# A change to a kernel

A Trainium2 kernel in Tile. Each change is traced through the code before it is run; then its result is given, and at the end why.

## The inputs

From the reference program:

~~~python
D_MODEL = 1024
BATCH = 1
SEQ = 256
DEPTH = 2
CONV_CH = D_MODEL // 2
CONV_WIDTH = 31
SB_HEADS = 8
SB_HEAD_DIM = 64
SB_WIDTH = SB_HEADS * SB_HEAD_DIM
Q_BLOCK = 128
EV_IN = 2 * CONV_CH + 3 * SB_WIDTH
EV_OUT_IN = CONV_CH + SB_WIDTH
LRU_WIDTH = D_MODEL
LRU_BLOCKS = 8
LRU_BLOCK_SIZE = LRU_WIDTH // LRU_BLOCKS
LRU_CONV_WIDTH = 4
LRU_C = 8.0
N_GROUPS = 4
EXPERTS_PER_GROUP = 4
N_EXPERTS = N_GROUPS * EXPERTS_PER_GROUP
TOP_K = 2
GROUP_SCORE_K = 2
D_FF_EXPERT = 512
MOE_BLOCK = 128
N_EVEN = (DEPTH + 1) // 2
N_ODD = DEPTH // 2
EPS = 1e-6
HEAD_DIM = 64
D_ATTN = 512
N_ATTN_HEADS = D_ATTN // HEAD_DIM
D_SGU = 512
N_SGU_GROUPS = 4
SGU_GROUP_DIM = D_SGU // N_SGU_GROUPS
CHUNK = 128
D_MIX = D_ATTN + D_SGU
D_IN = 3 * D_ATTN + 2 * D_SGU
D_FF = 2816
DILATED_PATTERNS = ((128, 1), (512, 4), (2048, 16))
ROPE_THETA = 500000.0
ROPE_DIM = HEAD_DIM // 4
NEG_INF = -1e30
_first_inputs = second_inputs
_narrow_inputs = second_inputs
_drawn_inputs = setup_inputs
def setup_inputs(seed=0):
    out = dict(first_inputs(seed))
    for name, value in second_inputs(seed + 1).items():
        if name != "x":
            out[name + "_2"] = value
    return out
def setup_inputs(seed=0):
    import zlib
    import numpy as np
    out = dict(_drawn_inputs(seed))
    spreads = {}
    factors = {'od_rg_b': 8.0, 'od_ig_b': 3.741}
    for name, (base, spread) in spreads.items():
        noise = np.random.default_rng([zlib.crc32(name.encode()), seed]).standard_normal(out[name].shape)
        drawn = base * np.exp(spread * noise) if base else spread * noise
        out[name] = __import__('jax').numpy.asarray(drawn.astype(out[name].dtype))
    for name, factor in factors.items():
        out[name] = (out[name] * factor).astype(out[name].dtype)
    return out
~~~

## The kernel

This version passes the check below. Parts that the changes do not touch are left out, as marked.

~~~python
import math
from contextlib import ExitStack
import numpy as np
import concourse.bass as bass
import concourse.tile as tile
from concourse import mybir
from concourse._compat import with_exitstack
import concourse._compat as _compat
def _quiet(msg, *args, **kwargs):
    pass
_compat.warn_once_per_call_stack = _quiet
_compat.log.warn_once_per_call_stack = _quiet
try:
    import concourse.bass as _b
    _b.log.warn_once_per_call_stack = _quiet
except Exception:
    pass
F32 = mybir.dt.float32
F32R = mybir.dt.float32r
I32 = mybir.dt.int32
AF = mybir.ActivationFunctionType
OP = mybir.AluOpType
AX = mybir.AxisListType
PSUM = bass.MemoryType.PSUM
P = 128
T = 256
D = 1024
KD = D // P
EPS = 1e-6
NEG = -1e30
DFF = 2816
KF = DFF // P
NRAW = 9
# ... lines 34 to 67 stand in the diff
        ("ln_b", _fm(i["ev_ln_b"][0])),
        ("q_g", np.concatenate([i["ev_q_g"][0]] * 2)[:, None]),
        ("k_g", np.concatenate([i["ev_k_g"][0]] * 2)[:, None]),
        ("cv_w", np.ascontiguousarray(i["od_conv_w"][0].T.reshape(8, P, 4).transpose(1, 0, 2)).reshape(P, 32)),
        ("cv_b", _fm(i["od_conv_b"][0])),
# ... lines 73 to 79 stand in the diff
    ]
_VEC_W = [("c", 8), ("mix_g", 16), ("ffn_g", 16), ("nf1", 16), ("nmx", 16), ("nf2", 16), ("mod_b", 96),
          ("dw_w", 124), ("dw_b", 4), ("ln_g", 4), ("ln_b", 4), ("q_g", 1), ("k_g", 1), ("cv_w", 32),
          ("cv_b", 8), ("rg_b", 8), ("ig_b", 8), ("lam", 8), ("rt_w", 128), ("sgu_b", 8), ("na", 8), ("ns", 8)]
_VOFF = {}
_o = 0
for _n, _w in _VEC_W:
    _VOFF[_n] = (_o, _w)
    _o += _w
VECN = _o
def _constants():
    r = np.arange(P)
    t = np.arange(T)
    parts = []
    def add(name, a):
        parts.append((name, np.ascontiguousarray(a.reshape(P, -1), dtype=np.float32)))
    add("ident", np.eye(P))
    add("sum4", (r[:, None] % 32 == np.arange(16)[None, :]))
    add("ones_d", np.full((P, P), 1.0 / 512))
    add("head_d", (r[:, None] // 64 == r[None, :] // 64) / 64.0)
    add("ntri", -(r[:, None] >= r[None, :]).astype(np.float32))
    add("nones", -np.ones((P, P)))
    add("ones", np.ones((P, P)))
    add("before", (r[:, None] < r[None, :]).astype(np.float32))
    add("slot", np.broadcast_to(r + 1, (P, P)))
# ... lines 105 to 128 left out
def kernel_body(ctx: ExitStack, tc: tile.TileContext, a, out, stop=None, dbg=None):
    nc = tc.nc
    V, S, G, TE = nc.vector, nc.scalar, nc.gpsimd, nc.tensor
    def pool(name, bufs=1, **kw):
        return tc.tile_pool(name=name, bufs=bufs, **kw)
    def phase(name, bufs=1):
        return tc.tile_pool(name=name, bufs=bufs, reuse_waits="tile")
    cp = ctx.enter_context(pool("const"))
    raws = [(ctx.enter_context(pool("raw", NRAW)), NRAW)]
    parts_ = [(ctx.enter_context(pool("hl", NHL)), NHL)]
    turns = {}
# ... lines 140 to 147 left out
    psT = ctx.enter_context(pool("psT", 2, space=PSUM))
    bank, open_banks = {}, ctx.enter_context(ExitStack())
# ... lines 150 to 155 left out
    banks(acc=6)
# ... lines 157 to 169 left out
        nc.sync.dma_start(rbias, bass.AP(tensor=a["router_b"].tensor, offset=a["router_b"].offset,
                                         ap=[[0, P], [1, 16]]))
# ... lines 172 to 174 left out
    def cc(name):
        o, w = _COFF[name]
        return cst[:, o:o + w]
    ident = cc("ident")
# ... lines 179 to 183 left out
    V.memset(epst, EPS)
    def shaped(t_, shape):
        n = int(np.prod(shape[1:]))
        v = t_[:, :n]
        if len(shape) == 3:
            v = v.rearrange("p (a b) -> p a b", b=shape[2])
        elif len(shape) == 4:
            v = v.rearrange("p (a b c) -> p a b c", b=shape[2], c=shape[3])
        return v
    def acc(shape=(P, 512), dt=F32, tag="acc"):
        return shaped(bank[tag].tile([P, 512], dt, name=tag, tag=tag), shape)
    def tpb(shape=(P, 512), dt=F32):
        return shaped(psT.tile([P, 512], dt, name="tp", tag="tp"), shape)
    def tok(t):
        return slice(t * P, (t + 1) * P)
    def half(h):
        return slice(h * 512, (h + 1) * 512)
    def load(ap):
# ... lines 202 to 207 stand in the diff
        with after(begin):
            S.activation(H, src, AF.Copy)
        with after(then):
            eng.tensor_tensor(L, src, H.bitcast(F32), op=OP.subtract)
    turn_of = [0]
    def loadw(ap, pool_every=0, lead=(), begin=None, then=None):
        w = load(ap)
        n, b = ap.shape[1] // 2, ap.shape[2]
        parts = []
        for i in range(2):
            H, L = [shaped(v, (P, n, b)) for v in turn_in(parts_, ("wH", "wL"))]
            turn_of[0] += 1
            split(H, L, w[:, n * i:n * i + n, :],
                  G if i in lead or pool_every and not turn_of[0] % pool_every else V, begin, then)
            parts += [(H[:, j, :], L[:, j, :]) for j in range(n)]
        return parts
    def mm3(o, aH, aL, bH, bL, start, stop):
        TE.matmul(o, aH, bH, start=start, stop=False)
        TE.matmul(o, aH, bL, start=False, stop=False)
        return TE.matmul(o, aL, bH, start=False, stop=stop)
    def kp(w):
        return w.rearrange("(k p) n -> p k n", p=P)
    def small(shape, name, dt=F32, bufs=None):
        return sm.tile([P] + list(shape), dt, name=name, tag=name, bufs=bufs)
    def rstd_of(r, ss, n):
        ms = small([1], "ms")
        V.tensor_scalar(ms, ss, 1.0 / n, EPS, op0=OP.mult, op1=OP.add)
        G.tensor_tensor(r, ms, mhalf, op=OP.pow)
# ... lines 236 to 239 left out
    cond = cp.tile([P, KD], F32, name="cond")
    S.activation(cond, vv("c"), AF.Silu)
    condb = cp.tile([P, KD, 32], F32, name="condb")
    V.tensor_copy(condb, cond.unsqueeze(2).to_broadcast([P, KD, 32]))
    early = {}
    def mod_load(layer, c, hf):
        return load(kp(a["mod_w"][layer])[:, 4 * hf:4 * hf + 4, c * 512:(c + 1) * 512])
    def mod_chunk(layer, c, begin=None):
        ps = acc()
        for hf in range(2):
            raw = early.pop((layer, c, hf), None)
            if raw is None:
                raw = mod_load(layer, c, hf)
            with after(begin):
                for j in range(4):
                    TE.matmul(ps[32 * j:32 * j + 32, :], condb[:, 4 * hf + j, :], raw[:, j, :],
                              start=hf == 0, stop=hf == 1)
        return ps
    def mod_cols(layer, part, h, col, begin=None):
        m4 = small([512], "t512")
# ... lines 260 to 266 stand in the diff
        m4 = small([512], "t512")
        j = 4 * layer + 2 * (part // 3) + h
        sel = cc("sum4")[:, j:j + 1].to_broadcast([P, P])
        pr = acc()
        S.activation(m4, mod_chunk(layer, 2 * part + h, begin), AF.Copy)
        with after(begin):
            TE.matmul(pr, sel, mrow, start=True, stop=False)
        TE.matmul(pr, sel, m4, start=False, stop=True)
        S.activation(row[:, half(h)], pr, AF.Copy)
    def gain_col(A, g, sc, h):
        hs = slice(4 * h, 4 * h + 4)
        V.scalar_tensor_tensor(A[:, hs], sc[:, hs], 1.0, g[:, hs], op0=OP.add, op1=OP.mult)
    class Next:
        def __init__(self, pl=None, gain=None, routed=False):
            self.ss, self.r = small([2, 2], "ss4"), small([2], "rs", bufs=6)
            self.gain, self.routed = gain, routed
            self.H = self.L = self.f = None
            if pl is not None:
                self.H = pl.tile([P, KD, T], F32R, name="xTH", bufs=1)
                self.L = pl.tile([P, KD, T], F32R, name="xTL", bufs=1)
        def route(self, pl, features_pool):
            self.pl = features_pool
            self.f = features_pool.tile([P, KD, T], F32, name="xT", bufs=1)
            self.xH = pl.tile([P, 2, D], F32R, name="xH", bufs=1)
            self.xL = pl.tile([P, 2, D], F32R, name="xL", bufs=1)
        def take(self, t, h):
            xt = x[:, t, half(h)]
# ... lines 294 to 300 stand in the diff
                    V.tensor_copy(self.f[:, 4 * h:4 * h + 4, tok(t)], ps)
            elif self.H is not None:
                features(xt, t, 4 * h, self.gain[:, 4 * h:4 * h + 4], self.H, self.L)
            junk = small([512], "t512")
            if t == 0 or self.H is not None or not (self.routed or h):
                S.activation(junk, xt, AF.Square, accum_out=self.ss[:, t, h:h + 1])
            else:
                V.scalar_tensor_tensor(junk, xt, 1.0, xt, op0=OP.mult, op1=OP.mult,
                                       accum_out=self.ss[:, t, h:h + 1])
            if h:
                s = small([1], "ss")
                V.tensor_add(s, self.ss[:, t, 0:1], self.ss[:, t, 1:2])
                rstd_of(self.r[:, t:t + 1], s, D)
                for hh in range(2 if self.routed else 0):
                    xn = self.pl.tile([P, 512], F32, name="xn", bufs=2)
                    S.activation(xn, x[:, t, half(hh)], AF.Copy, scale=self.r[:, t:t + 1])
                    split(self.xH[:, t, half(hh)], self.xL[:, t, half(hh)], xn, G)
    def normed(pl, r):
        xn = pl.tile([P, 2, D], F32, name="xn")
        for h in range(2):
            V.tensor_scalar(xn[:, 0, half(h)], x[:, 0, half(h)], r[:, 0:1], None, op0=OP.mult)
            S.activation(xn[:, 1, half(h)], x[:, 1, half(h)], AF.Copy, scale=r[:, 1:2])
        return xn
    def transposed(pl, xn, A):
        f = pl.tile([P, KD, T], F32, name="f")
        for k2 in range(4):
# ... lines 327 to 340 left out
    def features(src, t, k0, gain, H, L, begin=None):
        ps = tpb((P, 4, P))
# ... lines 343 to 350 left out
    def add_rows(ps, t, h, row):
        tmp = small([512], "t512")
# ... lines 353 to 356 left out
    def out_proj(w, H, L, order, add, take, first=()):
        ps = [[acc() for h in range(2)] for t in range(2)]
        n = len(order)
        def part(i, kk, t, w):
# ... lines 361 to 364 left out
        held = []
        for i, k2 in enumerate(order):
            ws = first[i] if i < len(first) else out_unit(w, k2)
# ... lines 368 to 387 left out
    def proj_f(wi, col, hH, hL, lead=((), ()), then=None, ps=None, halves=(0, 1)):
        ps = ps or [acc((P, 2, T)) for _ in range(2)]
        for hf in halves:
            ws = unit(wi, col, hf, lead=lead[hf])
# ... lines 392 to 404 left out
    def proj_t(wi, col, n, hH, hL, lead=0, between=None):
        ps = [acc((P, n)) for _ in range(2)]
        step = 2048 // n
        for u in range(KD // step):
            ws = unit(wi, col, u, lead=(0, 1) if u < lead else ()) if n == 512 else loadw(wi[:, step * u:step * (u + 1), col:col + n])
# ... lines 410 to 423 left out
    def input_features(H, L, nx, A, B, late=((), ()), between=None):
# ... lines 425 to 439 left out
    def even_mixer(nx, A, B, late, fill, nxt, ready):
        wi = kp(a["ev_in_w"][0])
        A_VAL, A_GATE, Q, K_, V_ = 0, 512, 1024, 1536, 2048
        with phase("evf") as pf, ExitStack() as inner:
# ... lines 444 to 466 left out
                gate = pp.tile([P, 4, T], F32, name="gate")
# ... lines 468 to 497 left out
            with phase("eva") as pa:
# ... lines 499 to 563 left out
                for c in range(4):
                    V.tensor_mul(cv[:, c, :], cv[:, c, :], rs)
                    last = S.activation(sq[:, c, :], cv[:, c, :], AF.Silu, bias=vv("ln_b")[:, c:c + 1],
# ... lines 567 to 577 left out
        S.activation(y_, y_, AF.Exp, scale=-1.0)
        V.tensor_scalar(s_, y_, 2.0, None, op0=OP.add)
# ... lines 580 to 587 left out
        V.scalar_tensor_tensor(pol, lam, 0.0, pol, op0=OP.min, op1=OP.add)
        V.tensor_scalar(nc8, pol, -8.0, None, op0=OP.mult)
        V.tensor_scalar(pol, pol, 8.0, None, op0=OP.mult)
        return pol, nc8
    def odd_mixer(nx, A, B, fill, nxt, ready):
        wi = kp(a["od_in_w"][0])
        c8, nc8 = lru_decay()
        with phase("odf") as pf, ExitStack() as inner:
# ... lines 596 to 628 left out
            for c in range(KD):
                p_ = acc((P, T))
                TE.matmul(p_, rgw[:, c, :], xc[:, c, :], start=True, stop=True)
                S.activation(r[:, c, :], p_, AF.Sigmoid, bias=vv("rg_b")[:, c:c + 1])
                p_ = acc((P, T))
# ... lines 634 to 640 left out
            for c in range(0, KD, 2):
# ... lines 642 to 645 left out
                last = S.activation(th[:, cs, :], th[:, cs, :], AF.Sqrt)
# ... lines 647 to 651 left out
            first = [out_unit(a["od_out_w"][0], k2) for k2 in (0, 1)[:AHEAD[1]]]
# ... lines 653 to 659 left out
            out_proj(a["od_out_w"][0], featH, featL, (0, 1, 2, 3),
                     lambda ps, t, h: add_rows(ps, t, h, g1), nxt.take, first)
    class Router:
        def __init__(self, pl, layer, A2, B2):
            self.A2, self.B2 = A2, B2
            self.w = pl.tile([P, KD, 32], F32, name="rtA")
            self.b = pl.tile([P, 16], F32, name="rtB")
            self.t = pl.tile([P, 16, KD], F32, name="rtT")
            self.sc2, self.layer = col[layer, 4], layer
        def prepare(self):
            for h in range(2):
                gain_col(self.A2, vv("ffn_g")[:, 8 * self.layer:8 * self.layer + 8], self.sc2, h)
            rt = vv("rt_w").rearrange("p (k e) -> p k e", e=16)
            G.memset(self.w[:, :, 16:], 0.0)
            V.tensor_mul(self.w[:, :, :16], rt, self.A2.unsqueeze(2).to_broadcast([P, KD, 16]))
            ps = tpb((P, 16))
            V.tensor_mul(self.t, rt.rearrange("p k e -> p e k"), self.B2.unsqueeze(1).to_broadcast([P, 16, KD]))
            V.tensor_reduce(self.b, self.t, axis=AX.X, op=OP.add)
            TE.matmul(ps, cc("ones"), self.b, start=True, stop=True)
            V.tensor_copy(self.b, ps)
    def moe(layer, nx, rt, g2, fill, logits_in):
        w1, w3, w2 = a["ex_w1"][layer], a["ex_w3"][layer], a["ex_w2"][layer]
        A2, B2, xH, xL = rt.A2, rt.B2, nx.xH, nx.xL
# ... lines 683 to 692 stand in the diff
                bj_ = b.unsqueeze(2).to_broadcast([P, n, 4, 4])
                gt, ge = [s_[:, :16 * n].rearrange("p (n i j) -> p n i j", i=4, j=4) for s_ in scratch]
                rk = m((n, 4), f"rk{n}")
                V.tensor_tensor(gt, bj_, bi_, op=OP.is_gt)
                V.tensor_tensor(ge, bj_, bi_, op=OP.is_equal)
                V.tensor_mul(ge, ge, tie.unsqueeze(1).to_broadcast([P, n, 4, 4]))
                V.tensor_add(gt, gt, ge)
                V.tensor_reduce(rk, gt, axis=AX.X, op=OP.add)
                return rk
            lg = acc((P, 2, 16))
            for t in range(2):
                ps = acc((P, P))
                for k in range(KD):
                    TE.matmul(ps[32 * (k % 4):32 * (k % 4) + 32, :], rt.w[:, k, :], nx.f[:, k, tok(t)],
# ... lines 707 to 719 stand in the diff
            hi, lo, top = m((8, 2), "hi"), m((8, 2), "lo"), m((3, 8), "top")
            V.tensor_tensor(hi, b2[:, :, :, 0], b2[:, :, :, 1], op=OP.max)
            V.tensor_tensor(lo, b2[:, :, :, 0], b2[:, :, :, 1], op=OP.min)
            V.tensor_tensor(top[:, 0, :], hi[:, :, 0], hi[:, :, 1], op=OP.max)
            V.tensor_tensor(top[:, 1, :], hi[:, :, 0], hi[:, :, 1], op=OP.min)
# ... lines 725 to 780 stand in the diff
                    for kk in range(2):
# ... lines 782 to 847 stand in the diff
            def combine(yH, yL, ohT):
                for t in range(2):
                    for h in range(2):
                        ps = acc()
# ... lines 852 to 937 stand in the diff
            tL = pf.tile([P, KF, T], F32R, name="tL", bufs=1)
            pend = []
            def flush():
                for hm, t, c0, n in pend:
                    ps = tpb((P, n // P, P))
                    for j in range(n // P):
                        TE.transpose(ps[:, j, :], hm[:, j * P:(j + 1) * P], ident)
                    ks = slice(c0 // P, (c0 + n) // P)
                    split(tH[:, ks, tok(t)], tL[:, ks, tok(t)], ps)
                pend.clear()
            for c0 in range(0, DFF, 512):
                n = min(512, DFF - c0)
                gate = proj_t(kp(wg), c0, n, nx.H, nx.L, 0 if c0 else lead)
                up = proj_t(kp(wu), c0, n, nx.H, nx.L)
                flush()
                r = nx.r
                for t in range(2):
                    hm = pf.tile([P, 512], F32, name="hm", bufs=3)[:, :n]
                    S.activation(hm, gate[t], AF.Silu, scale=r[:, t:t + 1])
                    V.scalar_tensor_tensor(hm, up[t], r[:, t:t + 1], hm, op0=OP.mult, op1=OP.mult)
                    pend.append((hm, t, c0, n))
            flush()
            def add(ps, t, h):
                V.scalar_tensor_tensor(x[:, t, half(h)], ps, 0.5, x[:, t, half(h)], op0=OP.mult, op1=OP.add)
            out_proj(wd, tH, tL, tuple(range(KF // 2)), add, nxt.take)
    def mixer2(l, nx, nxt):
        wi = kp(a["w_in_2"][l])
        Q, K_, V_, U, G_ = 0, 512, 1024, 1536, 2048
        MIX_AT = 512
        with phase("mx") as pm:
# ... lines 968 to 979 left out
            def emit(o, t, k0, gain, begin=None):
                sq = small([512], "t512")
                ss = small([1], "ss1")
# ... lines 983 to 986 left out
            def scores(t, h4):
                ps = [acc((P, 2, T)) for _ in range(2)]
                for i in range(2):
                    for s in range(2):
                        rows = slice(64 * s, 64 * s + 64)
# ... lines 992 to 995 left out
                for s in range(2):
                    for i in range(2):
                        for part in range(2):
                            last = TE.matmul(ps[s][:, i, :], identr, lnc[part][:, t, :], start=False,
                                             stop=i == 1 and part == 1)
                return (*ps, last)
            with phase("mxq", 2) as pq:
                gated = []
                pg = proj_t(wi, G_, 512, nx.H, nx.L)
# ... lines 1005 to 1031 left out
                for col, H, L, scale in ((Q, qH, qL, 0.125), (K_, kH, kL, 1.0)):
# ... lines 1033 to 1045 left out
                    for t in range(2):
                        pt = tpb((P, 4, P))
# ... lines 1048 to 1063 left out
                def weigh(t, h4, ps, out, sums):
                    for s in range(2):
                        mx = small([2], "mx")
                        V.tensor_reduce(mx, ps[s], axis=AX.X, op=OP.max, negate=True)
                        w = pa.tile([P, 2, T], F32, name="w")
                        hd = [4 * h4 + 2 * i + s for i in range(2)]
                        for i in range(2):
                            S.activation(w[:, i, :], ps[s][:, i, :], AF.Exp, bias=mx[:, i:i + 1],
                                         accum_out=sums[:, hd[i]:hd[i] + 1])
                        pt = tpb((P, 2, 2, P))
                        for i in range(2):
                            for c in range(2):
                                TE.transpose(pt[:, i, c, :], w[:, i, tok(c)], ident)
                        wT = pa.tile([P, 2, 2, P], F32, name="wT")
                        S.activation(wT, pt, AF.Copy)
                        for i in range(2):
                            hs = slice(64 * hd[i], 64 * hd[i] + 64)
                            for c in range(2):
                                TE.matmul(out[:, hs], wT[:, i, c, :], v[:, c, hs], start=c == 0, stop=c == 1)
# ... lines 1083 to 1108 left out
        g2 = rp.tile([P, D], F32, name="g2")
# ... lines 1110 to 1112 left out
        for hf in range(2):
# ... lines 1114 to 1212 left out
~~~

## The check

Each version is built for the chip and then run in the instruction-level simulator with its race detector on. The run must end, and the outputs must be finite and agree with the reference within bounds. A version can fail by a data race, a semaphore race, a deadlock, NaN or inf, wrong values, a read of memory that it has not written, or a refusal by the build. The simulator fills memory that was never written with NaN and refuses most reads of bytes that still belong to an earlier tile. Tile gives a tile its slot at its first write; tiles of one tag take their slots in the order in which the code first writes them, while other ready work may be reordered; a deadlock over slots is found when the kernel is built. The race detector takes semaphore waits and drains, with what follows from them, as order. Queue order serves between TensorE's matmuls and transposes, except in the row-tile case below; on another engine it does not order a compute instruction's write after an earlier compute instruction's read, whatever the distance. It also counts as data races, when nothing orders them, two engines on one PSUM bank and 32-partition quadrant, reads included; two matmuls from different row tiles of one tiling mode into one bank and quadrant; and two Pool instructions in which different Q7 cores both read or both write the same 16 partitions, the cores being counted from each operand's start partition. A wait on an engine's compute instruction covers its earlier compute instructions. Most reads of SBUF or PSUM bytes last written under another tensor's name are refused, padding included.

## Change 1, to the kernel above

~~~diff
--- before.py
+++ after.py
@@ -34,34 +34,36 @@
 RX = 1
 NHL = 4
 NPOOL = 1
-PAIR_AT = 2
 LEAD = ((0, 1), (0,), (0, 1), ())
 FLEAD = 2
 CAT = 2
-W1L = (0,)
 CB = 12
 CS = 3
 AHEAD = (1, 2)
 NEXT = 4
 MFILL = ((2, 0), (2, 0))
 THEN = (512, None)
-POOL_EVERY = 6
 FILL1 = (0, 1, 1)
 FILLS = (0, 0, 2, 2, 1, 1, 2, 2)
 _VEC = {}
 def _fm(v):
     v = np.asarray(v)
     return np.ascontiguousarray(v.reshape(-1, P).T)
+def _fq(v):
+    return np.ascontiguousarray(np.asarray(v).reshape(2, P, 4).transpose(1, 0, 2).reshape(P, 8))
+def _mod_b(b):
+    return np.concatenate([(_fq if part in (3, 4) else _fm)(b[l].reshape(6, D)[part])
+                           for l in range(2) for part in range(6)], 1)
 def _vec_parts(i):
     two = lambda n: np.concatenate([_fm(i[n][0]), _fm(i[n][1])], 1)
     return [
         ("c", _fm(i["c"][0])),
         ("mix_g", two("mix_norm_g")),
-        ("ffn_g", two("ffn_norm_g")),
+        ("ffn_g", np.concatenate([_fq(i["ffn_norm_g"][l]) for l in range(2)], 1)),
         ("nf1", two("norm_ffn1_2")),
         ("nmx", two("norm_mix_2")),
         ("nf2", two("norm_ffn2_2")),
-        ("mod_b", two("mod_b")),
+        ("mod_b", _mod_b(np.asarray(i["mod_b"]))),
         ("dw_w", np.ascontiguousarray(i["ev_dw_w"][0].T.reshape(4, P, 31).transpose(1, 0, 2)).reshape(P, 124)),
         ("dw_b", _fm(i["ev_dw_b"][0])),
         ("ln_g", _fm(i["ev_ln_g"][0])),
@@ -73,7 +75,7 @@
         ("rg_b", _fm(i["od_rg_b"][0])),
         ("ig_b", _fm(i["od_ig_b"][0])),
         ("lam", _fm(i["od_lam"][0])),
-        ("rt_w", np.ascontiguousarray(i["router_w"].reshape(KD, P, 16).transpose(1, 0, 2)).reshape(P, 128)),
+        ("rt_w", np.ascontiguousarray(i["router_w"].reshape(2, P, 4, 16).transpose(1, 0, 2, 3)).reshape(P, 128)),
         ("sgu_b", np.ascontiguousarray(i["sgu_b_2"].transpose(2, 0, 1)).reshape(P, 8)),
         ("na", two("out_norm_attn_2")),
         ("ns", two("out_norm_sgu_2")),
@@ -202,6 +204,19 @@
         v = shaped(*turn_in(raws, ("raw",)), ap.shape)
         nc.sync.dma_start(v, ap)
         return v
+    def chunks(ap, spare=False):
+        n, nr = ap.shape[1], sum(k for _, k in raws)
+        if not spare:
+            i = turns["all"] = turns.get("all", -1) + 1
+        if not spare and i % (nr + NHL) < nr:
+            v = load(ap)
+            return [v[:, j, :] for j in range(n)]
+        out_ = []
+        for tag in ("wH", "wL"):
+            v = shaped(parts_[0][0].tile([P, 1024], F32, name="raw" + tag, tag=tag, bufs=NHL), (P, n // 2, ap.shape[2]))
+            nc.sync.dma_start(v, ap[:, len(out_):len(out_) + n // 2, :])
+            out_ += [v[:, j, :] for j in range(n // 2)]
+        return out_
     def after(ins):
         return tc.issue_after(ins.ins) if ins else ExitStack()
     def split(H, L, src, eng=V, begin=None, then=None):
@@ -260,7 +275,8 @@
         S.activation(m4, mod_chunk(layer, 2 * part + h, begin), AF.Copy)
         pc = tpb((P, 4))
         for j in range(4):
-            TE.matmul(pc[:, j:j + 1], m4[:, j * P:(j + 1) * P], cc("sum4")[:, 0:1], start=True, stop=True)
+            rows = m4[:, j::4] if part in (3, 4) else m4[:, j * P:(j + 1) * P]
+            TE.matmul(pc[:, j:j + 1], rows, cc("sum4")[:, 0:1], start=True, stop=True)
         o = layer * 48 + part * 8 + 4 * h
         V.tensor_add(col[:, 4 * h:4 * h + 4], pc, vv("mod_b")[:, o:o + 4])
     def mod_rows(layer, part, h, row, begin=None):
@@ -294,7 +310,7 @@
             if self.routed:
                 ps = tpb((P, 4, P))
                 for j in range(4):
-                    TE.transpose(ps[:, j, :], xt[:, j * P:(j + 1) * P], ident)
+                    TE.transpose(ps[:, j, :], xt[:, j::4], ident)
                 if h:
                     S.activation(self.f[:, 4 * h:4 * h + 4, tok(t)], ps, AF.Copy)
                 else:
@@ -683,10 +699,10 @@
         with phase("moe") as pm, ExitStack() as pxs:
             m = lambda shape, name, dt=F32: pm.tile([P] + list(shape), dt, name=name)
             sc, bs, gs = m((2, 16), "sc"), m((2, 16), "bs"), m((2, 4), "gs")
-            gates, den, pos = m((8, 4), "gates"), m((2,), "den"), m((2, 4), "pos")
-            cnt, flag, flagi = m((4,), "cnt"), m((2,), "flag"), m((2,), "flagi", I32)
-            posO, gateO = m((2,), "posO"), m((2, 4), "gateO")
+            gates, den, pos = m((8, 4), "gates"), m((2,), "den"), m((2, 16), "pos")
+            cnt, flag, flagi = m((16,), "cnt"), m((1,), "flag"), m((1,), "flagi", I32)
             tie = cc("tie").rearrange("p (i j) -> p i j", j=4)
+            slot = cc("slot")
             scratch = [m((P,), f"p4{t}") for t in range(2)]
             def rank(b, n):
                 bi_ = b.unsqueeze(3).to_broadcast([P, n, 4, 4])
@@ -707,13 +723,13 @@
                               start=k < 4, stop=k >= 4)
                 p4 = scratch[t]
                 V.tensor_copy(p4, ps)
-                summed = TE.matmul(lg[:, t, :], p4, cc("sum4"), start=True, stop=True)
+                TE.matmul(lg[:, t, :], p4, cc("sum4"), start=True, stop=True)
             r = nx.r
             fills = filler(fill)
             fills(MFILL[layer][0])
             for t in range(2):
                 V.scalar_tensor_tensor(sc[:, t, :], lg[:, t, :], r[:, t:t + 1], rt.b, op0=OP.mult, op1=OP.add)
-            scored = S.activation(sc, sc, AF.Sigmoid)
+            S.activation(sc, sc, AF.Sigmoid)
             V.tensor_add(bs, sc, rbias.unsqueeze(1).to_broadcast([P, 2, 16]))
             b8 = bs.rearrange("p t (g e) -> p (t g) e", e=4)
             b2 = bs.rearrange("p t (g i e) -> p (t g) i e", i=2, e=2)
@@ -725,56 +741,42 @@
             V.tensor_tensor(top[:, 2, :], lo[:, :, 0], lo[:, :, 1], op=OP.max)
             V.tensor_tensor(top[:, 1, :], top[:, 1, :], top[:, 2, :], op=OP.max)
             V.tensor_add(gs.rearrange("p t g -> p (t g)"), top[:, 0, :], top[:, 1, :])
-            gp = m((2, 12), "gp")
-            G.memset(gp, 0.0)
-            gflat, gall = gp[:, 0, 0:8], gp[:, 1, 8:12]
-            gsel = gflat.rearrange("p (t g) -> p t g", t=2)
-            V.tensor_scalar(gsel, rank(gs, 2), 0.0, None, op0=OP.is_equal)
-            V.tensor_copy(gp[:, 1, 4:8], gsel[:, 0, :])
-            V.tensor_add(gall, gsel[:, 0, :], gsel[:, 1, :])
+            sel = m((2, 48), "sel")
+            G.memset(sel, 0.0)
+            gsel = m((8,), "gsel")
+            V.tensor_scalar(gsel, rank(gs, 2).rearrange("p t g -> p (t g)"), 0.0, None, op0=OP.is_equal)
+            chosen = sel[:, 0, 0:32].rearrange("p (n e) -> p n e", e=4)
+            V.scalar_tensor_tensor(chosen, rank(b8, 8), 2.0, gsel.unsqueeze(2).to_broadcast([P, 8, 4]),
+                                   op0=OP.is_lt, op1=OP.mult)
+            V.tensor_copy(sel[:, 1, 16:32], sel[:, 0, 0:16])
+            V.tensor_add(sel[:, 1, 32:48], sel[:, 0, 0:16], sel[:, 0, 16:32])
             fills(MFILL[layer][1])
-            pp = tpb((P, 12))
-            TE.matmul(pp, cc("before"), gp[:, 0, :], start=True, stop=False)
-            TE.matmul(pp, cc("ones"), gp[:, 1, :], start=False, stop=True)
-            V.scalar_tensor_tensor(pos, pp[:, 0:8].rearrange("p (t g) -> p t g", t=2), 1.0, gsel,
+            pp = tpb((P, 48))
+            TE.matmul(pp, cc("before"), sel[:, 0, :], start=True, stop=False)
+            TE.matmul(pp, cc("ones"), sel[:, 1, :], start=False, stop=True)
+            V.scalar_tensor_tensor(pos.rearrange("p t e -> p (t e)"), pp[:, 0:32], 1.0, sel[:, 0, 0:32],
                                    op0=OP.add, op1=OP.mult)
+            V.tensor_copy(cnt, pp[:, 32:48])
             logits_in.close()
             px = pxs.enter_context(phase("moex", 2))
-            def one_hot(*places, tag="oh"):
-                if tag == "oh":
-                    oh = px.tile([P, 2, 2 * P], F32R, name="oh", bufs=1)
-                else:
-                    oh = px.tile([P, 2, 512], F32R, name=tag, bufs=2)
-                for i, place in enumerate(places):
-                    for t in range(2):
-                        V.tensor_scalar(oh[:, t, tok(i)], cc("slot"), place[:, t:t + 1], None, op0=OP.is_equal)
+            def one_hot(q):
+                oh = px.tile([P, 2, 2 * P], F32R, name="oh", bufs=2)
+                for t in range(2):
+                    V.tensor_tensor(oh[:, t, :].rearrange("p (e s) -> p e s", s=64),
+                                    slot[:, :64].unsqueeze(1).to_broadcast([P, 4, 64]),
+                                    pos[:, t, 4 * q:4 * q + 4].unsqueeze(2).to_broadcast([P, 4, 64]), op=OP.is_equal)
                 return oh
-            first = one_hot(pos[:, :, 0], pos[:, :, 1])
-            V.tensor_scalar(cnt, pp[:, 8:12], 128.0, None, op0=OP.is_gt)
-            V.tensor_reduce(flag[:, 0:1], cnt, axis=AX.X, op=OP.add)
-            V.tensor_mul(cnt, cnt, cc("number"))
-            V.tensor_reduce(flag[:, 1:2], cnt, axis=AX.X, op=OP.add)
-            flagged = V.tensor_copy(flagi, flag)
-            es = rank(b8, 8)
-            V.scalar_tensor_tensor(es, es, 2.0, sc.rearrange("p t (g e) -> p (t g) e", e=4), op0=OP.is_lt, op1=OP.mult)
-            V.tensor_mul(gates, es, gflat.unsqueeze(2).to_broadcast([P, 8, 4]))
+            first = one_hot(0)
+            V.tensor_reduce(flag, cnt, axis=AX.X, op=OP.max)
+            V.tensor_scalar(flag, flag, 64.0, None, op0=OP.is_gt)
+            V.tensor_copy(flagi, flag)
             g4t = gates.rearrange("p (t g) e -> p t g e", t=2)
+            V.tensor_mul(gates, chosen, sc.rearrange("p t (g e) -> p (t g) e", e=4))
             V.tensor_reduce(den, g4t, axis=AX.XY, op=OP.add)
             V.reciprocal(den, den)
             V.tensor_mul(g4t, g4t, den.unsqueeze(2).unsqueeze(3).to_broadcast([P, 2, 4, 4]))
-            V.tensor_reduce(posO, pos, axis=AX.X, op=OP.max)
-            V.tensor_scalar(posO, posO, -128.0, None, op0=OP.add)
-            V.tensor_reduce(gateO, gates.rearrange("p (t g) e -> p t e g", t=2), axis=AX.X, op=OP.add)
-            def gather(oh, gates_of, between=None, bank=tpb):
-                n, N = len(gates_of), P * len(gates_of)
-                pg = acc((P, 2, 4))
-                for i, gate in enumerate(gates_of):
-                    for t in range(2):
-                        TE.matmul(pg[:, i, :], oh[:, t, tok(i)].bitcast(F32), gate(t), start=t == 0, stop=t == 1)
-                gg = px.tile([P, 2, 4], F32, name="gg")
-                V.tensor_copy(gg[:, :n, :], pg[:, :n, :])
-                gH = [px.tile([P, KD, P], F32R, name="gH", bufs=3) for _ in range(n)]
-                gL = [px.tile([P, KD, P], F32R, name="gL", bufs=3) for _ in range(n)]
+            gate16 = gates.rearrange("p (t g) e -> p t (g e)", t=2)
+            def gathered(oh, N, between=None, bank=tpb):
                 held = []
                 def rows(k2):
                     ps = bank((P, 2, N))
@@ -782,66 +784,82 @@
                         k = 2 * k2 + kk
                         for t in range(2):
                             for part in (xH, xL):
-                                TE.matmul(ps[:, kk, :], part[:, t, k * P:(k + 1) * P], oh[:, t, :N],
-                                          start=part is xH and t == 0 and kk == 0,
+                                TE.matmul(ps[:, kk, :], part[:, t, 512 * (k // 4) + k % 4:512 * (k // 4) + 512:4],
+                                          oh[:, t, :N], start=part is xH and t == 0 and kk == 0,
                                           stop=part is xL and t == 1 and kk == 1)
                     return ps
                 for k2 in range(4):
                     if between and not k2:
                         held = [rows(0), rows(1)]
                         between()
+                    if not k2:
+                        xg = px.tile([P, KD, 2 * P], F32, name="xg", bufs=2)
                     ps = held.pop(0) if held else rows(k2)
-                    fg = shaped(px.tile([P, 512], F32, name="fg", bufs=1), (P, 2, N))
                     for kk in range(2):
                         k = 2 * k2 + kk
-                        if k2 % 2:
-                            S.activation(fg[:, kk, :], ps[:, kk, :], AF.Identity, bias=B2[:, k:k + 1],
+                        if kk:
+                            S.activation(xg[:, k, :N], ps[:, kk, :], AF.Identity, bias=B2[:, k:k + 1],
                                          scale=A2[:, k:k + 1])
                         else:
-                            V.tensor_scalar(fg[:, kk, :], ps[:, kk, :], A2[:, k:k + 1], B2[:, k:k + 1],
+                            V.tensor_scalar(xg[:, k, :N], ps[:, kk, :], A2[:, k:k + 1], B2[:, k:k + 1],
                                             op0=OP.mult, op1=OP.add)
-                    for i in range(n):
-                        split(gH[i][:, 2 * k2:2 * k2 + 2, :], gL[i][:, 2 * k2:2 * k2 + 2, :], fg[:, :, tok(i)])
+                n = N // P
                 pt = bank((P, 2, N), F32R)
                 for t in range(2):
                     for i in range(n):
                         TE.transpose(pt[:, t, tok(i)], oh[:, t, tok(i)], identr)
-                ohT = [px.tile([P, 2, P], F32R, name="ohT", bufs=3) for _ in range(n)]
+                ohT = [px.tile([P, 2, P], F32R, name="ohT", bufs=4) for _ in range(n)]
                 for i in range(n):
                     S.activation(ohT[i], pt[:, :, tok(i)].bitcast(F32), AF.Copy)
-                return [(ohT[i], gg[:, i, :], gH[i], gL[i]) for i in range(n)]
-            def pair(g, between=None):
-                oh = one_hot(pos[:, :, g], pos[:, :, g + 1]) if g else first
-                gat[g], gat[g + 1] = gather(oh, [lambda t, g=g + i: gates[:, 4 * t + g, :] for i in range(2)], between)
-            def up(n, gH, gL, w, early=None):
+                return [(ohT[i], xg[:, :, tok(i)]) for i in range(n)]
+            def four(q, between=None):
+                oh = one_hot(q) if q else first
+                gg = px.tile([P, 2], F32, name="gg", bufs=2)
+                pg = acc((P, 2, 2))
+                for i in range(2):
+                    for t in range(2):
+                        TE.matmul(pg[:, i, :], oh[:, t, tok(i)].bitcast(F32),
+                                  gate16[:, t, 4 * q + 2 * i:4 * q + 2 * i + 2], start=t == 0, stop=t == 1)
+                for s in range(2):
+                    V.tensor_copy(gg[64 * s:64 * s + 64, :], pg[64 * s:64 * s + 64, :, s])
+                for i, (ohT, xg) in enumerate(gathered(oh, 2 * P, between)):
+                    pairs[2 * q + i] = (gg[:, i:i + 1], ohT, xg)
+            def rows4(w, hf):
+                return w.rearrange("(h p j) n -> p h j n", h=2, j=4)[:, hf]
+            def rows2(w, hf):
+                return w.rearrange("(h p j) n -> p h j n", h=2, j=2)[:, hf]
+            def up(two, xg):
                 ps = acc()
                 for hf in range(2):
-                    ws = early[hf] if early else loadw(kp(w[n])[:, 4 * hf:4 * hf + 4, :], POOL_EVERY)
-                    for kk in range(4):
-                        k = 4 * hf + kk
-                        mm3(ps, gH[:, k, :], gL[:, k, :], *ws[kk], k == 0, k == 7)
+                    ws = two(hf)
+                    for j in range(4):
+                        k = 4 * hf + j
+                        for s in range(2):
+                            ss = slice(64 * s, 64 * s + 64)
+                            TE.matmul(ps[ss, :], xg[:, k, ss], ws[s][j], start=k == 0, stop=k == 7)
                 return ps
             def turn(hm, bank=tpb):
                 pt = bank((P, 4, P))
                 for k in range(4):
-                    TE.transpose(pt[:, k, :], hm[:, k * P:(k + 1) * P], ident)
-                tH = px.tile([P, 4, P], F32R, name="tH", bufs=1)
-                tL = px.tile([P, 4, P], F32R, name="tL", bufs=1)
-                split(tH, tL, pt)
-                return tH, tL
-            def down(tH, tL, n, y, first, last):
+                    TE.transpose(pt[:, k, :], hm[:, 256 * (k // 2) + k % 2:256 * (k // 2) + 256:2], ident)
+                tf = px.tile([P, 4, P], F32, name="tf", bufs=1)
+                S.activation(tf, pt, AF.Copy)
+                return tf
+            def down(two, tf):
+                y = [acc() for _ in range(2)]
                 for hf in range(2):
-                    ws = loadw(kp(w2[n])[:, 2 * hf:2 * hf + 2, :], POOL_EVERY)
-                    for kk in range(2):
+                    ws = two(hf)
+                    for j in range(2):
+                        k = 2 * hf + j
                         for h in range(2):
-                            down_part(tH, tL, ws, 2 * hf + kk, h, y, first, last)
-            def down_part(tH, tL, ws, k, h, y, first, last):
-                H, L = ws[k % 2]
-                mm3(y[h], tH[:, k, :], tL[:, k, :], H[:, half(h)], L[:, half(h)], first and k == 0, last and k == 3)
+                            for s in range(2):
+                                ss = slice(64 * s, 64 * s + 64)
+                                TE.matmul(y[h][ss, :], tf[:, k, ss], ws[s][j][:, half(h)], start=k == 0, stop=k == 3)
+                return y
             def weigh(y):
                 yH, yL = [px.tile([P, 2, 512], F32R, name="yp", bufs=2) for _ in range(2)]
                 for h in range(2):
-                    yg = px.tile([P, 512], F32, name="fg", bufs=1)
+                    yg = px.tile([P, 512], F32, name="yg", bufs=2)
                     V.tensor_mul(yg, y[h], g2[:, half(h)])
                     split(yH[:, h, :], yL[:, h, :], yg)
                 return yH, yL
@@ -852,86 +870,108 @@
                         TE.matmul(ps, ohT[:, t, :], yH[:, h, :], start=True, stop=False)
                         TE.matmul(ps, ohT[:, t, :], yL[:, h, :], start=False, stop=True)
                         V.tensor_add(x[:, t, half(h)], x[:, t, half(h)], ps)
-            def last_down(tH, tL, n, y, ohT):
-                ws = [loadw(kp(w2[n])[:, 2 * hf:2 * hf + 2, :], POOL_EVERY) for hf in range(2)]
-                for h in range(2):
-                    for k in range(4):
-                        down_part(tH, tL, ws[k // 2], k, h, y, False, True)
-                    yg = px.tile([P, 2, 512], F32, name="yp", bufs=2)[:, h, :]
-                    V.tensor_mul(yg, y[h], g2[:, half(h)])
-                    if not h:
-                        first_yg = yg
-                for h, yg in enumerate((first_yg, yg)):
-                    for t in range(2):
-                        ps = acc()
-                        TE.matmul(ps, ohT[:, t, :].bitcast(F32), yg, start=True, stop=True)
-                        V.tensor_add(x[:, t, half(h)], x[:, t, half(h)], ps)
+            loaded = {}
+            def weights(n, kind):
+                w, rows_ = ((w1, rows4), (w3, rows4), (w2, rows2))[kind]
+                def two(hf, later=False):
+                    key = n, kind, hf
+                    if key not in loaded:
+                        loaded[key] = [chunks(rows_(w[2 * n + s], hf)) for s in range(2)]
+                    return None if later else loaded.pop(key)
+                return two
+            def gated_(h1):
+                hm = px.tile([P, 512], F32, name="hm")
+                S.activation(hm, h1, AF.Silu)
+                return hm
             def overflow():
                 over = nc.values_load(flagi[0:1, 0:1], min_val=0, max_val=1)
-                grp = nc.values_load(flagi[0:1, 1:2], engines=[mybir.EngineType.SP], min_val=0, max_val=3)
                 with tc.If(over > 0):
-                    (ohT, gg, gH, gL), = gather(one_hot(posO, tag="yp"), [lambda t: gateO[:, t, :]], bank=acc)
-                    def rows(w, n, k, c0):
-                        t_ = px.tile([P, 512], F32, name="fg", bufs=1)
-                        nc.sync.dma_start(t_, w[bass.ds(n, 1), k * P:(k + 1) * P, c0:c0 + 512]
-                                          .rearrange("o p n -> p (o n)"))
-                        return t_
-                    def mm2(o, H, L, w, start, stop):
-                        TE.matmul(o, H.bitcast(F32), w, start=start, stop=False)
-                        TE.matmul(o, L.bitcast(F32), w, start=False, stop=stop)
-                    for e in range(4):
-                        n = grp * 4 + e
-                        hm = px.tile([P, 512], F32, name="hm")
-                        for w in (w1, w3):
-                            ps = acc()
-                            for k in range(KD):
-                                mm2(ps, gH[:, k, :], gL[:, k, :], rows(w, n, k, 0), k == 0, k == KD - 1)
-                            if w is w1:
-                                S.activation(hm, ps, AF.Silu)
-                            else:
-                                V.scalar_tensor_tensor(hm, ps, gg[:, e:e + 1], hm, op0=OP.mult, op1=OP.mult)
-                        tH, tL = turn(hm, acc)
-                        for h in range(2):
-                            y = acc()
-                            for k in range(4):
-                                mm2(y, tH[:, k, :], tL[:, k, :], rows(w2, n, k, 512 * h), k == 0, k == 3)
-                            yg = px.tile([P, 512], F32, name="fg", bufs=1)
-                            V.tensor_mul(yg, y, g2[:, half(h)])
-                            for t in range(2):
-                                ps = acc()
-                                TE.matmul(ps, ohT[:, t, :].bitcast(F32), yg, start=True, stop=True)
-                                V.tensor_add(x[:, t, half(h)], x[:, t, half(h)], ps)
-            pend, gat, y, done = None, {}, None, []
-            def finish(p_, tHL):
-                g, e, y = p_
-                down(*tHL, 4 * g + e, y, e == 0, e == 3)
-                if e == 3:
-                    done.append((*weigh(y), gat.pop(g)[0]))
-            first_w = [loadw(kp(w1[0])[:, 0:4, :], lead=(0, 1)),
-                       loadw(kp(w1[0])[:, 4:8, :], lead=W1L, begin=scored)]
-            pair(0, overflow)
+                    f = lambda shape, name, dt=F32: px.tile([P] + list(shape), dt, name=name, bufs=1)
+                    nb, inc, xi = f((16,), "nb"), f((16,), "inc"), f((2, 16), "xi")
+                    ids, idsi = f((9, 16), "ids"), f((9,), "idsi", I32)
+                    x12, g12, tmp = f((2, 2), "x12"), f((2, 2), "g12"), f((2, 16), "xt")
+                    V.tensor_scalar(nb, cnt, 64.0, None, op0=OP.is_gt)
+                    for n_ in (128.0, 192.0):
+                        V.scalar_tensor_tensor(nb, cnt, n_, nb, op0=OP.is_gt, op1=OP.add)
+                    V.tensor_copy(inc[:, 0:1], nb[:, 0:1])
+                    for e in range(1, 16):
+                        V.tensor_add(inc[:, e:e + 1], inc[:, e - 1:e], nb[:, e:e + 1])
+                    V.tensor_tensor(ids[:, :8, :], inc.unsqueeze(1).to_broadcast([P, 8, 16]),
+                                    slot[:, :8].unsqueeze(2).to_broadcast([P, 8, 16]), op=OP.is_lt)
+                    V.tensor_reduce(ids[:, 8, :8], ids[:, :8, :], axis=AX.X, op=OP.add)
+                    V.tensor_scalar(ids[:, 8, :8], ids[:, 8, :8], 15.0, None, op0=OP.min)
+                    V.tensor_copy(ids[:, 8, 8:9], inc[:, 15:16])
+                    V.tensor_copy(idsi, ids[:, 8, 0:9])
+                    V.tensor_sub(inc, inc, nb)
+                    V.tensor_scalar(inc, inc, 64.0, -64.0, op0=OP.mult, op1=OP.add)
+                    V.tensor_add(xi, pos, inc.unsqueeze(1).to_broadcast([P, 2, 16]))
+                    V.tensor_scalar(tmp, pos, 64.0, None, op0=OP.is_gt)
+                    V.tensor_mul(xi, xi, tmp)
+                    V.tensor_reduce(x12[:, 0, :], xi, axis=AX.X, op=OP.max)
+                    V.tensor_reduce(x12[:, 1, :], xi, axis=AX.X, op=OP.add)
+                    V.tensor_sub(x12[:, 1, :], x12[:, 1, :], x12[:, 0, :])
+                    for i in range(2):
+                        V.tensor_tensor(tmp, xi, x12[:, i, :].unsqueeze(2).to_broadcast([P, 2, 16]), op=OP.is_equal)
+                        V.tensor_mul(tmp, tmp, gate16)
+                        V.tensor_reduce(g12[:, i, :], tmp, axis=AX.X, op=OP.add)
+                    blocks = nc.values_load(idsi[0:1, 8:9], min_val=0, max_val=7)
+                    def two_blocks(i):
+                        if i:
+                            V.tensor_scalar(x12, x12, -128.0, None, op0=OP.add)
+                        oh = f((2, P), "oho", F32R)
+                        pg = acc((P, 1))
+                        for t in range(2):
+                            o1 = px.tile([P, 2, P], F32, name="o1", bufs=1)
+                            for n_ in range(2):
+                                V.tensor_scalar(o1[:, n_, :], slot, x12[:, n_, t:t + 1], None, op0=OP.is_equal)
+                            V.tensor_add(oh[:, t, :P], o1[:, 0, :], o1[:, 1, :])
+                            for n_ in range(2):
+                                TE.matmul(pg, o1[:, n_, :], g12[:, n_, t:t + 1], start=t == 0 and n_ == 0,
+                                          stop=t == 1 and n_ == 1)
+                        gg = f((1,), "ggo")
+                        V.tensor_copy(gg, pg)
+                        (ohT, xg), = gathered(oh, P, bank=acc)
+                        n2 = [nc.values_load(idsi[0:1, 2 * i + s:2 * i + s + 1], engines=[mybir.EngineType.SP],
+                                             min_val=0, max_val=15) for s in range(2)]
+                        def dyn(w, j):
+                            m_ = P * j
+                            return lambda hf: [chunks(w[bass.ds(n_, 1), m_ * hf:m_ * hf + m_, :]
+                                                      .rearrange("o (p j) n -> p (o j) n", j=j), True) for n_ in n2]
+                        hm = gated_(up(dyn(w1, 4), xg))
+                        V.scalar_tensor_tensor(hm, up(dyn(w3, 4), xg), gg, hm, op0=OP.mult, op1=OP.mult)
+                        combine(*weigh(down(dyn(w2, 2), turn(hm, acc))), ohT)
+                        if i < 3:
+                            with tc.If(blocks > 2 * (i + 1)):
+                                two_blocks(i + 1)
+                    two_blocks(0)
+            pend, pairs, done = None, {}, []
+            def finish(p_, tf):
+                n, ohT = p_
+                done.append((*weigh(down(weights(n, 2), tf)), ohT))
+            turns.pop("all", None)
+            for kind, hf in ((0, 0), (0, 1), (1, 0), (1, 1), (2, 0)):
+                weights(0, kind)(hf, True)
+            four(0, overflow)
             fills()
-            for g in range(4):
-                _, gg, gH, gL = gat[g]
-                for e in range(4):
-                    n = 4 * g + e
-                    h1 = up(n, gH, gL, w1, first_w if n == 0 else None)
-                    if done:
-                        combine(*done.pop())
-                    hm_ = px.tile([P, 512], F32, name="hm")
-                    S.activation(hm_, h1, AF.Silu)
-                    tHL = turn(hm) if pend is not None else None
-                    h3 = up(n, gH, gL, w3)
-                    hm = hm_
-                    V.scalar_tensor_tensor(hm, h3, gg[:, e:e + 1], hm, op0=OP.mult, op1=OP.mult)
-                    if e == PAIR_AT and g == 1:
-                        pair(2)
-                    if pend is not None:
-                        finish(pend, tHL)
-                    if e == 0:
-                        y = [acc() for _ in range(2)]
-                    pend = (g, e, y)
-            last_down(*turn(hm), 15, y, gat[3][0])
+            for n in range(8):
+                gg, ohT, xg = pairs.pop(n)
+                h1 = up(weights(n, 0), xg)
+                if done:
+                    combine(*done.pop())
+                hm_ = gated_(h1)
+                tf = turn(hm) if pend is not None else None
+                h3 = up(weights(n, 1), xg)
+                hm = hm_
+                V.scalar_tensor_tensor(hm, h3, gg, hm, op0=OP.mult, op1=OP.mult)
+                if n % 2 and n < 7:
+                    four(n // 2 + 1)
+                if pend is not None:
+                    finish(pend, tf)
+                pend = (n, ohT)
+            tf = turn(hm)
+            combine(*done.pop())
+            finish(pend, tf)
+            combine(*done.pop())
     def ffn(nx, wg, wu, wd, nxt, lead=0):
         with phase("ffn", 2) as pf:
             tH = pf.tile([P, KF, T], F32R, name="tH", bufs=1)
~~~

### Trace

1. Hunks in order.
- Constants PAIR_AT, W1L and POOL_EVERY go. `_fq` reorders `ffn_g` and `mod_b` parts 3 and 4, and `rt_w` changes likewise.
- `chunks` loads weights into the raw slots or the "wH"/"wL" slots as F32.
- `mod_cols` and `take` use step-4 slices.
- The routing tiles grow to 16 experts: `sel` (2,48), `pos` (2,16), `cnt` 16.
- One-hot blocks are 64 slots per expert. `gathered` and `four` make two expert pairs, with `xg` F32, `ohT` bufs 4, `gg`.
- `up` and `down` use plain fp32 matmuls on 64-column halves, with `tf`, `yg` and `yp`.
- `overflow` becomes nested Ifs of two 64-slot blocks each. The main loop runs over eight pairs.

2. Does the feature order agree? `take` puts feature 512h+4p+j on partition p, k=4h+j. `_fq` reshapes (2,P,4) to p, h, j, the same order. `rt_w` is (2,P,4,16) to p,h,j,e, the same. `mod_cols` with `m4[:, j::4]` puts 4p+j on row p for parts 3 and 4. In `gathered`, k=0 reads 0:512:4, k=5 reads 513:1024:4 and k=7 reads 515:1024:4, each 128 long. `rows4` gives w row 512h+4p+j. All agree. For the down step, `turn` takes 256*(k//2)+k%2 in steps of 2, and k=3 reads 257:512:2, 128 long. `rows2` gives 256h+2p+j. The orders match.

3. Are positions right? `sel[:,0,0:32]` holds the choices and columns 32:48 are zeroed by `G.memset(sel, 0.0)`. `sel[:,1]` is 0, then the t=0 choices, then the totals. So `pp` 0:16 counts earlier tokens of t=0, 16:32 adds all of t=0, and 32:48 is the count. The second matmul has start False on columns whose bits the first set. `pos` is count plus one, or 0 when not chosen. `slot` runs from 1, so 0 never matches. All 48 columns of both rows are written before the read.

4. Gates: expert 4q+2i+s. `pg[:, i, :]` gets two gate columns, and `gg[64*s:64*s+64, :]` takes column s of both i. Rows 64 to 127 of pair i therefore hold expert s=1. The group for i=1 starts after i=0 has stopped, so clearing the bits loses nothing. Both partition starts are 0 or 64, legal for Vector.

5. Can the column halves in `up` harm each other? s=0 writes `ps[0:64]`, quadrants 0 and 1. s=1 writes `ps[64:128]`, quadrants 2 and 3. The PSUM page of the Trainium skill clears bits per bank and written quadrant, so interleaved start flags stay apart. These are column tiles with full K, not row tiles, so no TensorE collision follows. The same holds in `down`, with one bank for each h. Operands are all F32, or F32R bitcast to F32 in `pg`.

6. Overflow arithmetic. `nb` counts thresholds 64, 128 and 192. Seven experts of 65 make 455 of the 512 assignments, so 7 blocks is the maximum, and `max_val=7` holds. `ids` counts inc < i+1, hence the owner of block i; the cap 15 covers unused ones. An exclusive sum of 0 turns pos 65 into 1. A token with no overflow has x12 = 0, matching no slot, so its summed `g12` meets zero rows of `o1`. With one overflow, sum minus max is 0, harmless too. The second level subtracts 128. For i=3, blocks 6 and 7 read `idsi` 6 and 7, inside nine columns. All nine columns of `ids[:, 8]` that are read were written: 0:8 by the reduce, 8 by the copy.

7. Dynamic loads: `w[ds, 512*hf:512*hf+512, :]` becomes [P,4,512] and for w2 [P,2,1024]. `chunks(..., True)` halves them into [P,1024] slots, 1024 elements each. The sizes fit.

8. Slots in `px`. At n=1, `four(1)` makes ohT 2 and 3 while 0 and 1 live: four slots. At n=3 the `combine` calls for 0 and 1 are past, 2 and 3 live, plus two: four. At n=7 no `four` runs. For `xg`, both views of a tile are used up by h3 of odd n before the next `four`, and two bufs serve. `yp` has two, and each `combine` comes before the next `weigh`. `hm`: the previous is transposed before h3's product, two live. `tf` is read by `down` before the next `turn`. At the end, `combine(*done.pop())` comes before `finish`, then once more; done holds one entry each time.

9. PSUM in `four(0, overflow)`: `held` fills both "tp" banks, and overflow passes `bank=acc` to `gathered` and `turn`. In it, up, down and weigh take acc tiles, at most two y and a further one. Six banks suffice.

10. Weight slots: five preloads of two chunks make 10. If nr = 9, indices 0 to 8 sit in raw and 9 in "wH"/"wL". The spare tiles in the If need two at a time with three free; the scheduler takes slots from a free pool, so they turn over. In n=1, indices 10 to 17 come while 8 and 9 are held; if nr = 9, 13 takes a raw slot freed by n=0.

11. Question: `fills()` stands after the preloads and before `up` of n=0. A remaining fill that calls `mod_load` would want a raw slot while all are held. Its acc tile would be written before h1's, closing a cycle. Whether any fill remains after `fills(MFILL[layer][0])` with 2, whether its loads were made early, and how many slots `raws` has in this phase are in lines left out. No printed line shows the cycle, so it stays a risk and not a finding.

12. Space: px is about oh 4, xg 16, ohT 4, hm 4, tf 2, yp 8, yg 4, overflow near 4, making 46 KiB. Before: oh 2, gH and gL 24, yp 8, ohT 3, hm 4, tH and tL 4, fg 2, making 47. No growth.

13. Removed names: `scored`, `summed` and `flagged` have no printed readers left. The removed `begin=scored` was only an ordering hint. `flagi` now has one column, and only `flagi[0:1, 0:1]` is read.

14. Weighing: index maps, positions, gates and overflow close. The riskiest new access is the pair of 64-column groups in one bank, closed by `ss = slice(64 * s, 64 * s + 64)`, which keeps the quadrants apart. The largest open doubt is a deadlock over raw slots at `fills()`, which the printed lines do not establish. The forecast is a pass.

Verdict before the run: it passes the check (chance of passing: 66 in 100).

### Result

The version passed the check. It also gave the right result on a Trainium2 chip.

## Why change 1 passed

A near version deadlocked:

~~~text
DeadlockException: Deadlock detected!
Tile oh_1959 (needed by I-1898, BassTileConditionalBlock from kernel.py::879) is waiting for a slot of tag 'oh' (without tag= or offset=, a tile's tag is its name) of pool 'moex' (bufs=2); only 1 of that tag's slots is held (by oh_1839), but this control-flow block can't start until as many are free as its body uses.
Tile tp_2785 (needed by I-2786, InstMatmult from kernel.py::787) is waiting for a slot of tag 'tp' (without tag= or offset=, a tile's tag is its name) of pool 'psT' (bufs=2); all of that tag's slots are held by tp_1866, tp_1875.
[cut]
~~~

From that version to this one (the hunks that bear on the fault; 6 others are left out):

~~~diff
--- before.py
+++ after.py
@@ -205,8 +205,9 @@
         nc.sync.dma_start(v, ap)
         return v
-    def chunks(ap):
+    def chunks(ap, spare=False):
         n, nr = ap.shape[1], sum(k for _, k in raws)
-        i = turns["all"] = turns.get("all", -1) + 1
-        if i % (nr + NHL) < nr:
+        if not spare:
+            i = turns["all"] = turns.get("all", -1) + 1
+        if not spare and i % (nr + NHL) < nr:
             v = load(ap)
             return [v[:, j, :] for j in range(n)]
@@ -910,5 +919,5 @@
                         if i:
                             V.tensor_scalar(x12, x12, -128.0, None, op0=OP.add)
-                        oh = px.tile([P, 2, 2 * P], F32R, name="oh", bufs=2)
+                        oh = f((2, P), "oho", F32R)
                         pg = acc((P, 1))
                         for t in range(2):
@@ -920,15 +929,15 @@
                                 TE.matmul(pg, o1[:, n_, :], g12[:, n_, t:t + 1], start=t == 0 and n_ == 0,
                                           stop=t == 1 and n_ == 1)
-                        gg = px.tile([P, 2], F32, name="gg", bufs=2)
-                        V.tensor_copy(gg[:, 0:1], pg)
+                        gg = f((1,), "ggo")
+                        V.tensor_copy(gg, pg)
                         (ohT, xg), = gathered(oh, P, bank=acc)
                         n2 = [nc.values_load(idsi[0:1, 2 * i + s:2 * i + s + 1], engines=[mybir.EngineType.SP],
                                              min_val=0, max_val=15) for s in range(2)]
                         def dyn(w, j):
-                            return [lambda hf, n_=n_: w[bass.ds(n_, 1), (512 if j == 4 else 256) * hf:
-                                                        (512 if j == 4 else 256) * (hf + 1), :]
-                                    .rearrange("o (p j) n -> p (o j) n", j=j) for n_ in n2]
+                            m_ = P * j
+                            return lambda hf: [chunks(w[bass.ds(n_, 1), m_ * hf:m_ * hf + m_, :]
+                                                      .rearrange("o (p j) n -> p (o j) n", j=j), True) for n_ in n2]
                         hm = gated_(up(dyn(w1, 4), xg))
-                        V.scalar_tensor_tensor(hm, up(dyn(w3, 4), xg), gg[:, 0:1], hm, op0=OP.mult, op1=OP.mult)
+                        V.scalar_tensor_tensor(hm, up(dyn(w3, 4), xg), gg, hm, op0=OP.mult, op1=OP.mult)
                         combine(*weigh(down(dyn(w2, 2), turn(hm, acc))), ohT)
                         if i < 3:
@@ -939,17 +948,18 @@
             def finish(p_, tf):
                 n, ohT = p_
-                done.append((*weigh(down([views(2 * n + s)[2] for s in range(2)], tf)), ohT))
-            first_w = [[chunks(views(s)[0](hf)) for s in range(2)] for hf in range(2)]
+                done.append((*weigh(down(weights(n, 2), tf)), ohT))
+            turns.pop("all", None)
+            for kind, hf in ((0, 0), (0, 1), (1, 0), (1, 1), (2, 0)):
+                weights(0, kind)(hf, True)
             four(0, overflow)
             fills()
             for n in range(8):
                 gg, ohT, xg = pairs.pop(n)
-                v2 = [views(2 * n + s) for s in range(2)]
-                h1 = up([v[0] for v in v2], xg, None if n else first_w)
+                h1 = up(weights(n, 0), xg)
                 if done:
                     combine(*done.pop())
                 hm_ = gated_(h1)
                 tf = turn(hm) if pend is not None else None
-                h3 = up([v[1] for v in v2], xg)
+                h3 = up(weights(n, 1), xg)
                 hm = hm_
                 V.scalar_tensor_tensor(hm, h3, gg, hm, op0=OP.mult, op1=OP.mult)
~~~

The risky place is `overflow`, an If opened inside `four(0, overflow)` while outer tiles are live. The message gives the rule: the block "can't start until as many are free as its body uses". In the near version the body also took tag 'oh' (`bufs=2`). `oh_1839`, likely the `first` one-hot, held one slot. Its remaining readers, the later `rows` and the transposes, come after the If and need 'tp' slots. Both were held by `tp_1866` and `tp_1875`, likely `held = [rows(0), rows(1)]`, whose evacuations also stand after the If. The block waited for 'oh', and 'oh' waited for work behind the block.

Here the body has its own one-hot: `oh = f((2, P), "oho", F32R)`. The outer `gg`, written before `gathered` and needed in `h3`, would hold a slot in the same way; `gg = f((1,), "ggo")` separates it. Inside the block, PSUM tiles come from `bank=acc`, not from 'tp'. Weights use the spare "wH"/"wL" path, kept apart from raw tiles preloaded for the main loop. That this path and the restart by `turns.pop("all", None)` were needed is likely but not run alone. The version passed and was right on the chip, so no cycle remained.

The trace in hindsight. Step 9 came nearest, with `held` filling 'tp' and the If using `bank=acc`; no step tested 'oh' or 'gg' against the If, so the deciding risk went unnamed. Step 9 also errs in counting `weigh` among the takers of acc tiles: it only reads `y`, while `gathered`, `turn` and `combine` do take them in the block. Step 10 is false in taking "two at a time with three free" as enough: by the message a block must find the slots its body uses free before it starts. Its "nr = 9" rests on left-out lines, since `raws` is a list summed in `chunks`; ten preload chunks (5 times 2) would all be raw if nr were 10 or more. Step 8's outer counts hold, but leave out the body's demand. The 46 and 47 KiB sums and the 455 of 512 assignments recount. The pass settles step 11's doubt about `fills()`.

To carry over. When a Tile If is opened while outer tiles are live, check for each tag of which its body writes new tiles that enough slots are free before the block starts, or that no holder of a slot still missing is still used in the block or behind it.
